# A change to a kernel

A Trainium2 kernel in raw Bass. Each change is traced through the code before it is run; then its result is given, and at the end why.

## The inputs

From the reference program:

~~~python
D_MODEL = 1024
BATCH = 1
SEQ = 256
DEPTH = 2
DEC_BATCH = 8
DEC_SEQ = 1
PAST_LEN = 2048
PAGE_SIZE = 128
D_MIX = D_MODEL
W_A = D_MIX // 4
G_A = 4
CONV_A = 31
W_B = D_MIX // 2
H_B = 4
DH_B = W_B // H_B
CONV_B = 4
MLSTM_CHUNK = 64
W_C = D_MIX // 4
H_C = 4
DH_C = W_C // H_C
CONV_C = 4
RG_C = 8.0
D_IN = 2 * W_A + 2 * W_B + 2 * W_C
SPLITS = [W_A, 2 * W_A, 2 * W_A + W_B, 2 * W_A + 2 * W_B, 2 * W_A + 2 * W_B + W_C]
D_FF = 11 * D_MODEL // 4
N_EXPERTS = 8
TOP_K = 2
D_FF_EXPERT = D_FF // 2
N_DENSE = (DEPTH + 1) // 2
N_MOE = DEPTH // 2
NORM_EPS = 1e-6
LN_EPS = 1e-5
kernel_name = 'hymba_conformer_mlstm_rglru_moe_step'
~~~

The reference program's inputs, by name, type and shape:

~~~text
x_prompt: float32 [1, 256, 1024]
x_sample: float32 [8, 1, 1024]
state_conv_a: float32 [2, 8, 30, 256]
state_conv_b: float32 [2, 8, 3, 512]
state_mlstm_C: float32 [2, 8, 4, 128, 128]
state_mlstm_n: float32 [2, 8, 4, 128]
state_mlstm_m: float32 [2, 8, 4]
state_conv_c: float32 [2, 8, 3, 256]
state_rglru_h: float32 [2, 8, 256]
norm_mix_g: float32 [2, 1024]
w_in: float32 [2, 1024, 2048]
conv_a_w: float32 [2, 31, 256]
conv_a_b: float32 [2, 256]
ln_a_g: float32 [2, 256]
ln_a_b: float32 [2, 256]
conv_b_w: float32 [2, 4, 512]
conv_b_b: float32 [2, 512]
w_q: float32 [2, 4, 128, 128]
w_k: float32 [2, 4, 128, 128]
w_v: float32 [2, 4, 128, 128]
w_ig: float32 [2, 1536, 4]
b_ig: float32 [2, 4]
w_fg: float32 [2, 1536, 4]
b_fg: float32 [2, 4]
gn_b_g: float32 [2, 512]
skip_b: float32 [2, 512]
conv_c_w: float32 [2, 4, 256]
conv_c_b: float32 [2, 256]
w_ra: float32 [2, 4, 64, 64]
b_ra: float32 [2, 256]
w_ix: float32 [2, 4, 64, 64]
b_ix: float32 [2, 256]
lam: float32 [2, 256]
w_out: float32 [2, 1024, 1024]
norm_ffn_g: float32 [2, 1024]
w_gate: float32 [1, 1024, 2816]
w_up: float32 [1, 1024, 2816]
w_down: float32 [1, 2816, 1024]
w_router: float32 [1, 1024, 8]
b_router: float32 [1, 8]
we_gate: float32 [1, 8, 1024, 1408]
we_up: float32 [1, 8, 1024, 1408]
we_down: float32 [1, 8, 1408, 1024]
norm_final_g: float32 [1024]
~~~

## The kernel

This version passes the check below. Parts that the changes do not touch are left out, as marked.

~~~python
from contextlib import ExitStack
import numpy as np
import concourse.bass as bass
from concourse import mybir
F32, F32R, BF16 = mybir.dt.float32, mybir.dt.float32r, mybir.dt.bfloat16
I32, U32 = mybir.dt.int32, mybir.dt.uint32
ALU, ACT, AX = mybir.AluOpType, mybir.ActivationFunctionType, mybir.AxisListType
P = 128
D = 1024
KT = D // P
TP, NB = 256, 8
T = TP + NB
# ... lines 13 to 15 left out
H = 4
# ... lines 17 to 22 left out
PB = 512
FGW = [512, 512, 384]
NEG = -1.0e30
RA, RB, RC, RN = 34, 31, 40, 5
PN0 = 0
PA0 = KT * RN
PC0 = PA0 + 2 * 2 * RA
PEND = PC0 + 2 * 2 * RC
# ... lines 31 to 50 left out
FIRST_UNIT = [sum(len(g[4]) for g in GROUPS[:i]) for i in range(len(GROUPS) + 1)]
# ... lines 52 to 75 left out
def build(nc, a, out):
    ctx = ExitStack()
    with ctx:
# ... lines 79 to 94 left out
        prm = sb("prm", [P, PEND])
        prmB = sb("prmB", [P, 4, 2 * RB])
        SA = sb("SA", [P, 2, 2 * NB * 30])
        c8 = sb("c8", [P, 2, 2, 2])
        m0 = sb("m0", [H, 2, NB])
        bg = sb("bg", [H, 2, 2])
# ... lines 101 to 108 left out
        before = sb("before", [P, P], BF16)
# ... lines 110 to 119 left out
        vT = sb("vT", [P, H, T], where=mix)
# ... lines 121 to 124 left out
        cb = sb("cb", [P, H, T], where=mix)
        xcp = sb("xcp", [P, 2, 3 + T], where=mix)
        xcv = sb("xcv", [P, 2, T], where=mix)
        gg = sb("gg", [P, 2, T], where=mix)
        ra = sb("ra", [P, 2, T], where=mix)
        ix = sb("ix", [P, 2, T], where=mix)
# ... lines 131 to 143 left out
        rows = sb("rows", [H, 7, T], where=mix)
# ... lines 145 to 217 left out
        ps = ctx.enter_context(nc.psum_tensor("ps", [P, 8, PB], F32))
# ... lines 219 to 222 left out
        S = {n: sem(n) for n in (
# ... lines 224 to 226 left out
            "pads", "copied", "mix_w", "ga_in", "sga_done", "apad_done", "gg_in", "gg_done", "sz_done",
            "diag_b", "cb_ps", "cb_done", "xcv_done", "v1_ones", "conv_a_done",
            "fold_ps", "gw_done", "wk_scaled", "gw_zero", "ri_ps", "ri_done", "rg_act", "rg_dve", "rg_sqrt", "rg_done",
            "lna_ps", "lna_xm", "lna_sq", "lna_rt", "lna_inv", "lna_wide", "lna_done",
            "q_ps", "k_ps", "v_ps", "q_out", "k_out", "v_out", "g_ps", "gate_f", "gate_ln", "rows_done",
            "kt_ps", "vt_ps", "ktok_done", "v1_done", "ct_dve", "em_done", "R_ps", "R_dve", "E_done", "dec_done",
            "s_ps", "P_done", "gcol_done", "vg_done", "cp_ps", "cp_out", "nq_ps", "nq_out", "num_ps", "var_done", "sd_done", "h_norm", "hT_ps", "sk_done",
            "cs_in", "split_hi", "split_lo", "spread", "cs_dec", "outer_ps", "cs_new", "cs_out", "Qm_done",
            "y_f32", "plane_ps", "plane_sum", "yb_done", "y_hi", "y_lo", "stored", "y_stored",
# ... lines 236 to 241 left out
        def A_(l, r, i):
            c = PA0 + i * 2 * RA + l * RA + r
            return prm[:, c:c + 1]
        def N_(k, r):
            c = PN0 + k * RN + r
            return prm[:, c:c + 1]
        def C_(l, r, i, n=1):
            c = PC0 + i * 2 * RC + l * RC + r
            return prm[:, c:c + n]
        def B_(l, r, i, n=1):
            c = l * RB + r
            return prmB[:, i, c:c + n]
# ... lines 254 to 257 left out
        def bank(b, w=PB, p=P):
            return ps[0:p, b, 0:w]
        def token_rows(j, half, m):
            return bank((4 if half else 1) + j, PB, m)
        def rg_temp(k):
            return wq[:, :, :, :].rearrange("p a b c -> p (a b c)")[:, 2 * T * k:2 * T * (k + 1)].rearrange("p (i t) -> p i t", i=2)
# ... lines 264 to 278 left out
        def _(sp):
            def parameters():
                for dst, src in ((prm[:, PA0:PEND], a["columns"][:, PA0:PEND]), (prmB[:, :, :], a["columns_b"]), (SA[:, :, :], a["state_a"]),
                                 (m0[:, :, :], a["state_m"]), (bg[:, :, :], a["gate_bias"])):
# ... lines 283 to 333 left out
        def _(pe):
            def norm(n):
                pe.wait_ge(S["norm_sq"], n + 1)
                for k in range(KT):
                    last = pe.matmul(bank(4, T), ones[:, :], n32[:, k, :], start=(k == 0), stop=(k == KT - 1))
                last.then_inc(S["norm_ps"], 1)
            def route_logits(half):
# ... lines 341 to 343 left out
                for k in range(4 * half, 4 * half + 4):
                    last = pe.matmul(bank(0, T, NE), wrt[:, k, :], xT[:, k, :], start=(k == 0), stop=(k == KT - 1))
# ... lines 346 to 363 left out
            def group(G, xhi, xlo, units=None, tiles=None):
# ... lines 365 to 372 left out
                for j in range(len(ks)) if units is None else units:
# ... lines 374 to 378 left out
                    hi, lo = unit(whi, u, len(ks[j]), w), unit(low, u, len(ks[j]), w)
                    for i in range(w // P) if tiles is None else tiles:
                        o = bank(4 * half + i, T)
                        for k, kx in enumerate(ks[j]):
# ... lines 383 to 385 left out
                            pe.matmul(o, hi[:, k, c], h_k, start=first, stop=False)
                            pe.matmul(o, hi[:, k, c], l_k, start=False, stop=False)
                            last = pe.matmul(o, lo[:, k, c], h_k, start=False, stop=end)
# ... lines 389 to 396 left out
            def warm_up(count, b):
                for _ in range(count):
                    pe.matmul(bank(b, TP), ident[:, :], ident[:, :].rearrange("p (o c) -> p o c", o=1).to_broadcast([P, 2, P]), start=True, stop=True)
            def conv(b, i, weights, src, state):
                o = bank(b + i, T)
# ... lines 402 to 419 left out
            def conv_b(l):
                pe.wait_ge(free[1], freed(20 * l + 1))
                pe.wait_ge(S["diag_b"], l + 1)
                for i in range(H):
                    if i == 3:
                        pe.wait_ge(S["gw_done"], l + 1)
                    last = conv(4, i, 4 * i, xbp, B_(l, 7, i, 24).rearrange("p (b k) -> p k b", k=3))
# ... lines 427 to 429 left out
            def mixer_gates(l):
                pe.wait_ge(S["cb_done"], l + 1)
                for t, src in enumerate((xbp[:, :, 3:3 + T], cb[:, :, :])):
                    for h in range(H):
                        w = gw[:, (1 - t) * H + h, :, :].rearrange("p g x -> p (g x)")[:, 0:36]
                        last = pe.matmul(bank(4, T, 36), w, src[:, h, :], start=(t == 0 and h == 0), stop=(t == 1 and h == H - 1))
                last.then_inc(S["g_ps"], 1)
            def mixer_products(l):
                pe.wait_ge(free[0], freed(20 * l + 2))
                for h in range(H):
                    last = pe.matmul(bank(h, T), wq[:, 0, h, :], cb[:, h, :], start=True, stop=True)
                last.then_inc(S["q_ps"], 1)
                pe.wait_ge(S["gate_f"], 3 * (l + 1))
                for h in range(H):
                    last = pe.matmul(bank(4 + h, T), wq[:, 1, h, :], cb[:, h, :], start=True, stop=True)
                last.then_inc(S["k_ps"], 1)
                pe.wait_ge(S["q_out"], l + 1)
                for h in range(H):
                    last = pe.matmul(bank(h, T), wq[:, 2, h, :], xbp[:, h, 3:3 + T], start=True, stop=True)
# ... lines 449 to 451 left out
                for g in range(2):
                    for i in range(2):
                        last = pe.matmul(bank(4 + 2 * g + i, T), wr[:, g, i, :], xcv[:, i, :], start=True, stop=True)
                last.then_inc(S["ri_ps"], 1)
            def mixer_broadcast(l):
                pe.wait_ge(S["v_out"], l + 1)
                pe.wait_ge(S["rows_done"], l + 1)
                for h in range(H):
                    pe.matmul(bank(h, T), ident[0:H, h:h + 1].to_broadcast([H, P]), rows[:, 4, :], start=True, stop=True)
                for j, (t0, n) in enumerate(TILES):
                    for r, row in enumerate((5, 3, 4) if j == 2 else (5, 3)):
                        c = COLS0 + (2 * j + r) * H
                        last = pe.transpose(ps[0:n, 3, c:c + H], rows[:, row, t0:t0 + n], ident[0:H, 0:H])
                last.then_inc(S["R_ps"], 1)
            def mixer_keys_turned(l):
                pe.wait_ge(S["ri_done"], 4 * (l + 1))
# ... lines 468 to 471 left out
            def mixer_values_turned(l):
                pe.wait_ge(S["ktok_done"], 3 * (l + 1))
                for j, (t0, n) in enumerate(TILES):
                    for h in range(H):
                        last = pe.transpose(ps[0:n, 4 + j, h * P:(h + 1) * P], vT[:, h, t0:t0 + n], ident[:, :])
# ... lines 477 to 492 left out
            def lna_mean(l):
                pe.wait_ge(S["conv_a_done"], 3 * (l + 1))
                pe.wait_ge(S["v1_done"], 3 * l + 2)
                for i in range(2):
                    last = pe.matmul(bank(4 + i, T), gmean[:, :], ac[:, i, :], start=True, stop=True)
# ... lines 498 to 514 left out
            def mixer_numerator(l):
                pe.wait_ge(S["lna_xm"], l + 1)
                pe.wait_ge(S["v1_done"], 3 * (l + 1))
                pe.wait_ge(S["nq_out"], l + 1)
# ... lines 519 to 527 left out
            def mixer_turn_back(l):
# ... lines 529 to 533 left out
                last.then_inc(S["hT_ps"], 1)
# ... lines 535 to 541 left out
            def sample_outers(l, r, b):
                pe.wait_ge(S["spread"], 3 * l + r + 1)
                pe.wait_ge(S["split_lo"], 2 * (l + 1))
                if r == 0:
                    pe.wait_ge(S["cp_out"], l + 1)
                    pe.wait_ge(S["yb_done"], l + 1)
# ... lines 548 to 551 left out
                for h in range(H):
                    last = pe.matmul(bank(b + h, ROUND[r] * (P + 2)), ks[0:ROWS, h * P:(h + 1) * P], spread_rows(r)[:, :, h, :], start=True, stop=True)
# ... lines 554 to 633 left out
            def expert(it, odd=False, last=False):
# ... lines 635 to 637 left out
                def into_hidden(c, b):
                    _, g, k0, kt, w = EU[c]
                    ready(c)
                    hi, lo = high_slot(odd, c)[:, 0:kt * w].rearrange("p (k c) -> p k c", k=kt), unit(low, c, kt, w)
                    for k in range(kt):
                        pe.matmul(bank(b, w), ehi[:, k0 + k, :], hi[:, k, :], start=(k0 + k == 0), stop=False)
                        pe.matmul(bank(b, w), ehi[:, k0 + k, :], lo[:, k, :], start=False, stop=False)
                        last = pe.matmul(bank(b, w), elo[:, k0 + k, :], hi[:, k, :], start=False, stop=(k0 + k == KT - 1))
                    last.then_inc(used, 1)
                def down(c):
                    _, g, k0, kt, w = EU[c]
                    ready(c)
                    hi, lo = high_slot(odd, c)[:, 0:kt * w].rearrange("p (k c) -> p k c", k=kt), unit(low, c, kt, w)
                    for k in range(kt):
                        t = k0 + k
                        for half in range(2):
                            s = slice(half * PB, (half + 1) * PB)
                            fh, fl = fhi[:, g % 2, t - 4 * g, :], flo[:, g % 2, t - 4 * g, :]
                            pe.matmul(bank(4 + half), fh, hi[:, k, s], start=(t == 0), stop=False)
                            pe.matmul(bank(4 + half), fh, lo[:, k, s], start=False, stop=False)
                            last = pe.matmul(bank(4 + half), fl, hi[:, k, s], start=False, stop=(t == 10))
# ... lines 659 to 738 left out
            for j, (t0, n) in enumerate(TILES):
                for half in range(2):
                    pe.wait_ge(S["last_y"], 2 if j else half + 1)
                    last = pe.matmul(bank(LAST_BANKS[j] + half, PB, n), pickT[:, t0:t0 + n], ysb[:, half * PB:(half + 1) * PB], start=True, stop=True)
                last.then_inc(S["last_ps"], 1)
        @block.scalar
        def _(act):
            steps = [0]
            def step(ins):
                steps[0] += 1
                ins.then_inc(S["act_step"], 1)
            def settle():
                act.wait_ge(S["act_step"], steps[0])
            act.dma_start(prm[:, PN0:PA0], a["columns"][:, PN0:PA0]).then_inc(S["gain_in"], 16)
            act.dma_start(xT[:, 0:4, :], a["x"][:, 0:4, :]).then_inc(S["x0_in"], 16)
            act.dma_start(xT[:, 4:8, :], a["x"][:, 4:8, :]).then_inc(S["x1_in"], 16)
            def hi(u):
                n = UNITS[u][3] * len(UNITS[u][4])
                act.wait_ge(raw_in[u % NRAW], landed(u))
                if u >= NHI:
                    act.wait_ge(used, u - NHI + 1)
                act.activation(whi[:, u % NHI, 0:n], raw[:, u % NRAW, 0:n], ACT.Copy).then_inc(hi_done, 1)
            def norm_high(n, half):
# ... lines 762 to 765 left out
                for k in range(4 * half, 4 * half + 4):
                    last = act.activation(normed(n, k, nhi), xT[:, k, :], ACT.Copy, scale=N_(k, NORM_ROW[n]))
# ... lines 768 to 772 left out
            def norm_root(n):
                act.wait_ge(S["norm_ps"], n + 1)
                act.activation(rstd[:, 0, :], bank(4, T), ACT.Sqrt, scale=1.0 / D, bias=EPS).then_inc(S["norm_rt"], 1)
            act.wait_ge(S["const_done"], 2)
            act.activation(spare[0:1, 0:1], ones[0:1, 0:1], ACT.Copy)
            def parameters_out():
                act.wait_ge(S["lam_abs"], 1)
                act.activation(lam_t[:, 1, :], lam_t[:, 0, :], ACT.Exp, scale=-1.0).then_inc(S["lam_exp"], 1)
            def layer(l):
                U = FIRST_UNIT[20 * l]
# ... lines 783 to 786 left out
                hi(U)
                if l == 0:
                    act.wait_ge(S["x1_in"], 16)
                    norm_high(0, 1)
                    hi(U + 1)
                else:
                    hi(U + 1)
                    norm_high(2, 1)
                norm_square(2 * l)
                hi(U + 2)
                norm_root(2 * l)
                hi(U + 3)
                if l == 0:
                    parameters_out()
                act.wait_ge(S["ga_in"], l + 1)
                act.activation(sga[:, :, :], sga[:, :, :], ACT.Sigmoid).then_inc(S["sga_done"], 1)
                act.wait_ge(S["mix_w"], 16 * MIX_DMAS * (l + 1))
                wk = wg[:, :, :].rearrange("p (h j) g -> p h j g", j=3)[:, :, 1, :]
                act.activation(wk, wk, ACT.Copy, scale=float(P) ** -0.5).then_inc(S["wk_scaled"], 1)
                hi(U + 4)
                hi(U + 5)
                if l == 0:
                    act.wait_ge(S["gw_zero"], 1)
                act.wait_ge(S["fold_ps"], l + 1)
                act.activation(gw[:, :, :, 0:H], ps[:, 7, FOLD0:FOLD0 + 4 * H * H].rearrange("p (c g x) -> p c g x", c=2 * H, g=2),
                               ACT.Copy).then_inc(S["gw_done"], 1)
                act.wait_ge(S["cb_ps"], l + 1)
# ... lines 814 to 848 stand in the diff
                act.activation(gs[:, :], cols[0:NB, 2, 0, :], ACT.Exp).then_inc(S["em_done"], 1)
                act.activation(gk[:, 1, :], gk[:, 0, :], ACT.Exp).then_inc(S["em_done"], 1)
                act.wait_ge(S["R_dve"], 3 * (l + 1))
                act.activation(dec[:, :, 0, :], ps[:, 0:4, TP:T], ACT.Exp).then_inc(S["dec_done"], 1)
                for h in range(H):
                    act.activation(E[:, h, 0:TP], E[:, h, 0:TP], ACT.Exp, bias=cols[:, 0, 0, h:h + 1])
                    last = act.activation(E[:, h, TP:384], E[:, h, TP:384], ACT.Exp, bias=cols[:, 1, 0, h:h + 1])
                last.then_inc(S["E_done"], 1)
                act.wait_ge(S["nq_ps"], l + 1)
                act.wait_ge(S["em_done"], 4 * (l + 1))
                for h in range(H):
                    act.activation(nq[:, h, :], ps[32 * h:32 * h + NB, 7, 0:P + 1], ACT.Copy, scale=gk[:, 1, h:h + 1])
                act.activation(qk[:, :, :], ps[0:NB, 7, QK0:QK0 + H * NB].rearrange("p (h b) -> p h b", h=H), ACT.Copy).then_inc(S["nq_out"], 1)
                act.wait_ge(S["v1_ones"], l + 1)
                act.wait_ge(S["vt_ps"], l + 1)
                for j in range(2):
                    act.activation(v1[:, j, :, 0:P], ps[:, 4 + j, :].rearrange("p (h c) -> p h c", h=H), ACT.Copy).then_inc(S["v1_done"], 1)
                act.activation(v1[0:NB, 2, :, P], gs[:, :], ACT.Copy)
# ... lines 867 to 877 stand in the diff
                act.wait_ge(S["R_ps"], l + 1)
                act.activation(vs[0:NB, :, P + 1], v1[0:NB, 2, :, P], ACT.Copy)
                act.activation(vs[0:NB, :, 0:P + 1], v1[0:NB, 2, :, :], ACT.Copy).then_inc(S["split_hi"], 1)
                act.activation(ks[0:NB, :], ktok[0:NB, 2, :], ACT.Copy).then_inc(S["split_hi"], 1)
                for j, (m, n) in enumerate(((2, P), (1, NB))):
                    act.wait_ge(S["lna_inv"], 2 * l + j + 1)
                    planes = slice(2 * j, 2 * j + m)
                    act.activation(lw[0:n, planes, :, :], lv[0:n, planes, :].rearrange("p j (c o) -> p j c o", o=1).to_broadcast([n, m, 4, 64]), ACT.Copy).then_inc(S["lna_wide"], 1)
                act.wait_ge(S["gcol_done"], l + 1)
                act.wait_ge(S["v1_done"], 3 * (l + 1))
                for h in range(H):
                    for c in range(2):
                        last = act.activation(vg[:, h, c, :], v1[:, c, h, :], ACT.Copy, scale=gcol[:, h, c:c + 1])
                last.then_inc(S["vg_done"], 1)
                act.activation(vs[64:64 + NB, :, 0:P + 1], v1[0:NB, 2, :, :], ACT.Copy).then_inc(S["split_hi"], 1)
                act.activation(ks[32:32 + NB, :], ktok[0:NB, 2, :], ACT.Copy).then_inc(S["split_hi"], 1)
                hi(U + 8)
                def spread(r):
                    for b in range(ROUND[r]):
                        last = act.activation(spread_rows(r)[:, b, :, :], vs[0:ROWS, :, :].bitcast(F32), ACT.Copy, scale=own[0:ROWS, 3 * r + b:3 * r + b + 1])
                    last.then_inc(S["spread"], 1)
                def decay(r, heads_):
                    for h in heads_:
                        for b in range(3 * r, 3 * r + ROUND[r]):
                            last = act.activation(Cs[:, h, b, :], Cs[:, h, b, :], ACT.Copy, scale=dec[:, h, 0, b:b + 1])
                    if heads_[-1] == H - 1:
                        last.then_inc(S["cs_dec"], 1)
                act.wait_ge(S["s_ps"], 4 * (l + 1))
                act.wait_ge(S["Qm_done"], 4 * (l + 1))
                act.wait_ge(S["split_hi"], 4 * (l + 1))
                act.wait_ge(S["split_lo"], 2 * l + 1)
                spread(0)
# ... lines 910 to 917 stand in the diff
                last.then_inc(S["y_f32"], 1)
                for h in range(H):
                    last = act.activation(cb[:, h, :], cb[:, h, :], ACT.Copy, scale=B_(l, 6, h))
                last.then_inc(S["sk_done"], 1)
                act.wait_ge(used, U + 8)
                act.wait_ge(S["y_f32"], l + 1)
                act.activation(nhi[:, 0:2, :], ac[:, :, :], ACT.Copy).then_inc(S["y_hi"], 1)
                act.wait_ge(S["rg_done"], l + 1)
# ... lines 926 to 932 stand in the diff
                decay(0, (2, 3))
                act.wait_ge(S["yb_done"], l + 1)
                act.activation(nhi[:, 2:6, :], cb[:, :, :], ACT.Copy).then_inc(S["y_hi"], 1)
                hi(U + 10)
                spread(1)
                decay(2, (0, 1, 2, 3))
                act.wait_ge(S["outer_ps"], 3 * l + 1)
                spread(2)
                hi(U + 11)
            layer(0)
            norm_high(1, 0)
            hi(12)
            hi(13)
            norm_high(1, 1)
            norm_square(1)
            hi(14)
            norm_root(1)
            for g in range(6):
                u, n = 12 + 4 * g, GROUPS[6 + 2 * g][3] // P
                hi(u + 3)
                hi(u + 4)
                act.wait_ge(free[0], freed(6 + 2 * g))
                act.activation(sg[:, 0:n, :], sg[:, 0:n, :], ACT.Silu).then_inc(S["silu_done"], 1)
                hi(u + 5)
                hi(u + 6)
                act.wait_ge(free[1], freed(7 + 2 * g))
                act.activation(hhi[:, 4 * g:4 * g + n, :], sg[:, 0:n, :], ACT.Copy).then_inc(S["hhi_done"], 1)
            for u in range(39, 48):
                hi(u)
# ... lines 962 to 967 left out
            def take_turned(it):
                first = isinstance(it, int) and it == 0
                for half in range(2):
# ... lines 971 to 975 left out
                    for k in range(4 * half, 4 * half + 4):
                        last = act.activation(ehi[:, k, :], ps[:, b, (k % 4) * P:(k % 4 + 1) * P], ACT.Copy, scale=N_(k, NORM_ROW[3]))
# ... lines 978 to 986 left out
            act.activation(spare[0:1, 1:2], ones[0:1, 0:1], ACT.Sqrt)
            act.wait_ge(S["stored"], 16 * STORES * DEPTH)
            act.wait_ge(S["lg_ps"], 1)
            act.activation(row8[:, :], bank(0, T, NE), ACT.Copy).then_inc(S["row_out"], 1)
            act.wait_ge(S["ms_done"], 1)
            act.activation(rcol[:, 0:3], ms[:, :], ACT.Sqrt, bias=EPS).then_inc(S["norm_rt"], 1)
            act.wait_ge(S["col_done"], 1)
            for half in range(2):
                c = slice(half * PB, (half + 1) * PB)
                for j, (_, n) in enumerate(TILES):
                    act.activation(xn[0:n, j, c], token_rows(j, half, n), ACT.Copy, scale=rcol[0:n, j:j + 1]).then_inc(S["xn_done"], 1)
            def expert(it, odd=False, last=False):
# ... lines 999 to 1002 left out
                def silu(g, c):
# ... lines 1004 to 1006 left out
                    act.activation(sgm[:, 0:FGW[g]], bank(2 * (g % 2), FGW[g]), ACT.Silu).then_inc(S["sgm_done"], 1)
                def f_high(g, b):
                    act.wait_ge(S["fT_ps"], it * 3 + g + 1)
                    w = FGW[g]
                    act.activation(fhi[:, g % 2, 0:w // P, :], bank(b, w).rearrange("p (k c) -> p k c", k=w // P), ACT.Copy).then_inc(S["fhi_done"], 1)
# ... lines 1012 to 1035 left out
                if last:
                    act.wait_ge(S["pickT_ps"], 1)
                    act.activation(pickT[:, :], bank(6, T), ACT.Copy).then_inc(S["pickT_out"], 1)
# ... lines 1039 to 1044 left out
            act.activation(gt[:, :, 1:2], gt[:, :, 0:1], ACT.Exp).then_inc(S["gate_exp"], 1)
            expert(0)
            def last_rows(it):
                act.wait_ge(used, it * NU + ND)
                for half in range(2):
                    act.activation(ysb[:, half * PB:(half + 1) * PB], bank(4 + half), ACT.Copy).then_inc(S["last_y"], 1)
# ... lines 1051 to 1065 left out
            for j, (_, n) in enumerate(TILES):
                act.wait_ge(S["fin_ms"], j + 1)
                act.activation(rcol[0:n, j:j + 1], ms[0:n, j:j + 1], ACT.Sqrt, bias=EPS).then_inc(S["fin_rt"], 1)
        @block.vector
        def _(dve):
            steps = [0]
            def step(ins):
                steps[0] += 1
                ins.then_inc(S["dve_step"], 1)
            def settle(back=0):
                dve.wait_ge(S["dve_step"], steps[0] - back)
            def lo(u):
                _, _, _, w, ks = UNITS[u]
                dve.wait_ge(hi_done, u + 1)
                split_low(dve, u, slice(0, len(ks) * w)).then_inc(lo_done, 1)
# ... lines 1081 to 1096 left out
            def conv_b_diagonals(l):
                if l == 1:
                    dve.wait_ge(used, FIRST_UNIT[20])
                for i in range(H):
                    for j in range(CB):
                        last = dve.tensor_scalar(diag[:, 4 * i + j, :], ident[:, :], B_(l, j, i), None, ALU.mult)
                last.then_inc(S["diag_b"], 1)
            def conv_c(l):
                for j in range(CC):
                    for i in range(2):
                        if j == 0:
                            step(dve.tensor_scalar(xcv[:, i, 0:TP], xcp[:, i, 0:TP], C_(l, 0, i), C_(l, 4, i), ALU.mult, ALU.add))
                        else:
                            settle(1)
                            step(dve.scalar_tensor_tensor(xcv[:, i, 0:TP], xcp[:, i, j:j + TP], C_(l, j, i), xcv[:, i, 0:TP], ALU.mult, ALU.add))
                k = CC - 1
                pv = lambda i: smp[:, 96 * i:96 * i + NB * k].rearrange("p (b k) -> p b k", k=k)
                for i in range(2):
                    wv = C_(l, 0, i, k).rearrange("p (o k) -> p o k", o=1).to_broadcast([P, NB, k])
                    step(dve.tensor_tensor(pv(i), C_(l, 16, i, 24).rearrange("p (b k) -> p b k", k=k), wv, ALU.mult))
                for i in range(2):
                    step(dve.tensor_scalar(xcv[:, i, TP:T], xcp[:, i, k + TP:k + T], C_(l, 3, i), C_(l, 4, i), ALU.mult, ALU.add))
# ... lines 1119 to 1122 left out
                return dve.tensor_tensor(xcv[:, :, TP:T], xcv[:, :, TP:T], red[:, 0:2, :], ALU.add)
            def samples_conv_a(l):
                k = CA - 1
                for i in range(2):
                    pv = smp[:, 0:NB * k].rearrange("p (b k) -> p b k", k=k)
                    c = PA0 + i * 2 * RA + l * RA
                    wv = prm[:, c:c + k].rearrange("p (o k) -> p o k", o=1).to_broadcast([P, NB, k])
# ... lines 1130 to 1137 left out
            def parameters_out():
                dve.wait_ge(S["prm_in"], 16 * PRM_DMAS)
                dve.wait_ge(S["const_done"], 2)
                lam = prm[:, PC0:PEND].rearrange("p (i l r) -> p i l r", i=2, l=2)[:, :, :, 7]
                L = [lam_t[:, k, :] for k in range(6)]
                lam4 = lambda t: t.rearrange("p (i l) -> p i l", i=2)
                dve.scalar_tensor_tensor(lam4(L[0]), lam, -1.0, lam, ALU.mult, ALU.max).then_inc(S["lam_abs"], 1)
                step(dve.tensor_scalar(lam4(L[5]), lam, 0.0, None, ALU.min))
                conv_b_diagonals(0)
                dve.wait_ge(S["lam_exp"], 1)
                step(dve.tensor_scalar(L[2], L[1], 2.0, None, ALU.add))
                settle()
                step(dve.reciprocal(L[2], L[2]))
                settle()
                step(dve.tensor_tensor(L[1], L[1], L[2], ALU.mult))
                settle()
                step(dve.tensor_tensor(L[3], L[1], L[1], ALU.mult))
                settle()
                step(dve.tensor_scalar(L[4], L[3], 1.0 / 17, None, ALU.mult))
                for n in (15, 13, 11, 9, 7, 5, 3):
                    settle()
                    step(dve.scalar_tensor_tensor(L[4], L[4], 1.0 / n, L[3], ALU.add, ALU.mult))
                settle()
                step(dve.scalar_tensor_tensor(L[4], L[4], 1.0, L[1], ALU.add, ALU.mult))
# ... lines 1162 to 1169 stand in the diff
                    norm_low(0, 0)
                    lo(U)
                norm_low(2 * l, 1)
                if l == 0:
                    lo(U + 1)
                lo(U + 2)
                norm_rms(2 * l)
                lo(U + 3)
                if l == 0:
                    parameters_out()
                dve.wait_ge(used, U + 2)
                if l == 1:
                    conv_b_diagonals(l)
                dve.wait_ge(S["pads"], 8 * l + 3)
                settle()
                scaled(sga[:, :, :], 2, 2).then_inc(S["ga_in"], 1)
                scaled(apad[:, :, 30:30 + T], 0, 2).then_inc(free[0], 1)
                dve.wait_ge(S["sga_done"], l + 1)
                dve.wait_ge(free[0], freed(20 * l))
                dve.tensor_tensor(apad[:, :, 30:30 + T], apad[:, :, 30:30 + T], sga[:, :, :], ALU.mult).then_inc(S["apad_done"], 1)
                lo(U + 4)
                lo(U + 5)
                dve.wait_ge(used, U + 4)
# ... lines 1193 to 1195 left out
                tmp, sq = rg_temp(0), rg_temp(1)
# ... lines 1197 to 1210 left out
                dve.wait_ge(used, U + 6)
                scaled(gg[:, :, :], 2, 2).then_inc(S["gg_in"], 1)
# ... lines 1213 to 1217 left out
                r = lambda k, c=slice(0, T): rows[:, k, c]
                pr, sa = slice(0, TP), slice(TP, T)
                dve.wait_ge(S["gate_f"], 3 * (l + 1))
                step(dve.tensor_scalar(r(6), r(1), 0.0, None, ALU.min))
                dve.wait_ge(S["gate_ln"], l + 1)
                settle()
                step(dve.tensor_tensor(r(6), r(6), r(2), ALU.subtract))
                settle()
                step(dve.memset(r(2, pr), 0.0))
                step(dve.tensor_tensor(r(2, sa), r(6, sa), m0[:, l, :], ALU.add))
                step(dve.tensor_tensor_scan(r(3, pr), r(6, pr), r(0, pr), 0.0, ALU.add, ALU.max))
                settle(1)
                step(dve.tensor_tensor_scan(r(1, pr), r(6, pr), r(2, pr), 0.0, ALU.add, ALU.add))
                step(dve.tensor_tensor(r(3, sa), r(2, sa), r(0, sa), ALU.max))
                settle()
                step(dve.tensor_tensor(r(4, pr), r(1, pr), r(3, pr), ALU.subtract))
                step(dve.tensor_tensor(r(5, pr), r(0, pr), r(1, pr), ALU.subtract))
                step(dve.tensor_tensor(r(4, sa), r(2, sa), r(3, sa), ALU.subtract))
                dve.tensor_tensor(r(5, sa), r(0, sa), r(3, sa), ALU.subtract).then_inc(S["rows_done"], 1)
                lo(U + 6)
                dve.wait_ge(S["R_ps"], l + 1)
                dve.tensor_copy(cols[:, 0:2, 0:2, :], ps[:, 3, COLS0:COLS0 + 4 * H].rearrange("p (j r h) -> p j r h", j=2, r=2)).then_inc(S["ct_dve"], 1)
                dve.tensor_copy(cols[0:NB, 2, 0:2, :], ps[0:NB, 3, COLS0 + 4 * H:COLS0 + 6 * H].rearrange("p (r h) -> p r h", r=2)).then_inc(S["ct_dve"], 1)
                dve.tensor_copy(gk[:, 0, :], ps[0:NB, 3, COLS0 + 6 * H:COLS0 + 7 * H]).then_inc(S["ct_dve"], 1)
                mask = tri[:, :, :].to_broadcast([P, H, P])
                dve.tensor_tensor(E[:, :, 0:P], ps[:, 0:4, 0:P], mask, ALU.add).then_inc(S["R_dve"], 1)
# ... lines 1244 to 1255 stand in the diff
                dve.wait_ge(S["em_done"], 4 * (l + 1))
                eye = ident[0:NB, 0:NB].rearrange("p (o b) -> p o b", o=1).to_broadcast([NB, H, NB])
                step(dve.tensor_tensor(qk[:, :, :], qk[:, :, :], eye, ALU.mult))
                settle()
                step(dve.tensor_reduce(gk[:, 2, :], qk[:, :, :], AX.X, ALU.add))
                dve.wait_ge(S["gcol_done"], l + 1)
                for h in range(H):
                    dve.wait_ge(S["s_ps"], 4 * l + h + 1)
                    last = dve.tensor_tensor(E[:, h, :], E[:, h, :], ps[:, h, 0:384], ALU.mult)
# ... lines 1265 to 1270 stand in the diff
                h0 = prm[:, PC0:PEND].rearrange("p (i l r) -> p i l r", i=2, l=2)[:, :, l, 8:16]
                step(dve.tensor_tensor(xcv[:, :, TP:T], ra[:, :, TP:T], h0, ALU.mult))
                for i in range(2):
# ... lines 1274 to 1285 stand in the diff
                    step(dve.scalar_tensor_tensor(nq[:, h, :], v1[0:NB, 2, h, :], gk[:, 2, h:h + 1], nq[:, h, :], ALU.mult, ALU.add))
                dve.wait_ge(S["split_hi"], 4 * l + 1)
# ... lines 1288 to 1293 stand in the diff
                def numerators(j, h):
                    if j == 2:
                        return nq[:, h, :]
                    return ps[:, 4 + 2 * j + h // 2, (h % 2) * (P + 1):(h % 2 + 1) * (P + 1)]
                dve.wait_ge(S["pads"], 8 * (l + 1))
                settle()
                dve.wait_ge(S["num_ps"], l + 1)
                for j in (2, 0, 1):
                    n = TILES[j][1]
                    if j == 2:
                        den, dst = nq[:, :, P], inv[0:n, j, :]
                        low_ = cols[0:n, j, 2, :]
                    else:
                        den = ps[:, 4 + 2 * j:6 + 2 * j, 0:2 * (P + 1)].rearrange("p b (h c) -> p b h c", h=2)[:, :, :, P]
                        dst = inv[:, j, :].rearrange("p (b h) -> p b h", b=2)
                        low_ = cols[:, j, 2, :].rearrange("p (b h) -> p b h", b=2)
                    step(dve.scalar_tensor_tensor(dst, den, -1.0, low_, ALU.mult, ALU.max))
                    settle()
                    step(dve.tensor_tensor(dst, dst, den, ALU.max))
                for j in (2, 0, 1):
                    n = TILES[j][1]
                    for h in range(H):
# ... lines 1316 to 1322 left out
                step(dve.reciprocal(inv[:, :, :], inv[:, :, :]))
                settle()
                step(dve.tensor_tensor(hr[:, :, :], inv[:, :, :], inv[:, :, :], ALU.mult))
                settle()
                dve.tensor_tensor(hr[:, :, :], hr[:, :, :], mv[:, :, :, 1], ALU.mult).then_inc(S["var_done"], 1)
                dve.wait_ge(S["sd_done"], l + 1)
                step(dve.reciprocal(hr[:, :, :], hr[:, :, :]))
                settle()
                step(dve.tensor_tensor(hr[:, :, :], hr[:, :, :], inv[:, :, :], ALU.mult))
                settle()
                for j, (_, n) in enumerate(TILES):
                    for h in range(H):
                        last = dve.tensor_scalar(ht[0:n, j, h * P:(h + 1) * P], numerators(j, h)[:, 0:P], mv[0:n, j, h, 0:1], hr[0:n, j, h:h + 1],
                                                 ALU.subtract, ALU.mult)
                last.then_inc(S["h_norm"], 1)
                dve.wait_ge(S["gg_done"], l + 1)
                dve.tensor_tensor(gg[:, :, :], gg[:, :, :], xcv[:, :, :], ALU.mult).then_inc(S["rg_done"], 1)
                lo(U + 8)
                dve.wait_ge(used, U + 8)
                dve.wait_ge(S["v_out"], l + 1)
                scaled(vT[:, :, :], 0, 4).then_inc(free[0], 1)
                dve.wait_ge(S["y_hi"], 3 * l + 1)
# ... lines 1345 to 1359 stand in the diff
                    dve.wait_ge(S["cs_dec"], 2 * l + r // 2 + 1)
                    dve.wait_ge(S["outer_ps"], 3 * l + r + 1)
                    new = ps[:, b:b + H, 0:ROUND[r] * (P + 2)].rearrange("p h (b c) -> p h b c", b=ROUND[r])[:, :, :, 0:P + 1]
                    dve.tensor_tensor(Cs[:, :, round_of(r), :], Cs[:, :, round_of(r), :], new, ALU.add).then_inc(S["cs_new"], 1)
                sample_states(0, 4)
                lo(U + 10)
                dve.wait_ge(S["outer_ps"], 3 * l + 2)
                for h in range(H):
                    for b in range(3, 6):
                        o = (b - 3) * (P + 2)
                        last = dve.scalar_tensor_tensor(Cs[:, h, b, :], Cs[:, h, b, :], dec[:, h, 0, b:b + 1], ps[:, 4 + h, o:o + P + 1], ALU.mult, ALU.add)
                last.then_inc(S["cs_new"], 1)
                lo(U + 11)
                dve.wait_ge(used, U + 10)
                dve.tensor_tensor(xT[:, 0:4, :], xT[:, 0:4, :], ps[:, 0:4, 0:T], ALU.add).then_inc(free[0], 1)
                if l == 0:
                    lo(12)
                    sample_states(2, 0)
                    norm_low(1, 0)
                    lo(13)
                else:
# ... lines 1381 to 1386 left out
                if l == 0:
                    dve.wait_ge(used, U + 12)
                    dve.tensor_tensor(xT[:, 4:8, :], xT[:, 4:8, :], ps[:, 4:8, 0:T], ALU.add).then_inc(free[1], 1)
                else:
                    for i in range(3):
                        dve.wait_ge(S["plane_ps"], i + 1)
                        dve.tensor_tensor(xT[:, 4 + i, :], xT[:, 4 + i, :], bank(4 + i, T), ALU.add).then_inc(S["plane_sum"], 1)
                    dve.wait_ge(used, U + 12)
                    dve.tensor_tensor(xT[:, 7, :], xT[:, 7, :], bank(7, T), ALU.add).then_inc(free[1], 1)
# ... lines 1396 to 1403 left out
            for g in range(6):
                u, n = 12 + 4 * g, GROUPS[6 + 2 * g][3] // P
                lo(u + 2)
# ... lines 1407 to 1413 left out
                lo(u + 3)
                dve.wait_ge(S["silu_done"], g + 1)
                step(dve.tensor_tensor(sg[:, 0:n, :], sg[:, 0:n, :], rstd[:, :, :].to_broadcast([P, n, T]), ALU.mult))
                lo(u + 4)
                lo(u + 5)
# ... lines 1419 to 1423 left out
            for g in range(2):
                for u in (range(38, 44), range(44, 48))[g]:
                    lo(u)
                if g == 1:
                    norm_low(2, 0)
                    lo(48)
                dve.wait_ge(used, 42 + 6 * g)
                dve.tensor_tensor(xT[:, 4 * g:4 * g + 4, :], xT[:, 4 * g:4 * g + 4, :], ps[:, 4 * g:4 * g + 4, 0:T], ALU.add).then_inc(free[g], 1)
            lo(49)
# ... lines 1433 to 1530 left out
            def expert(it, odd=False, last=False):
# ... lines 1532 to 1535 left out
                def product(g, c):
# ... lines 1537 to 1540 left out
                    dve.tensor_tensor(hm[:, g % 2, 0:FGW[g]], sgm[:, 0:FGW[g]], bank(2 * (g % 2) + 1, FGW[g]), ALU.mult).then_inc(S["hm_done"], 1)
                def f_low(g, b):
                    w = FGW[g]
                    dve.wait_ge(S["fhi_done"], it * 3 + g + 1)
                    dve.tensor_tensor(flo[:, g % 2, 0:w // P, :], bank(b, w).rearrange("p (k c) -> p k c", k=w // P),
# ... lines 1546 to 1601 left out
        def _(pool):
            steps = [0]
            def step(ins):
                steps[0] += 1
                ins.then_inc(S["pool_step"], 1)
            def settle(back=0):
                pool.wait_ge(S["pool_step"], steps[0] - back)
# ... lines 1609 to 1639 left out
            def layer(l):
# ... lines 1641 to 1665 left out
                pool.wait_ge(S["cp_out"], l + 1)
# ... lines 1667 to 1670 left out
                pool.dma_start(out["new_h"][l], xcv[:, :, 255:264]).then_inc(S["stored"], 16)
# ... lines 1672 to 1684 left out
            gains = prm[:, PN0:PA0].rearrange("p (k r) -> p k r", r=RN)[:, :, NORM_ROW[3]:NORM_ROW[3] + 1].to_broadcast([P, KT, NE])
# ... lines 1686 to 1690 left out
            with nc.allow_non_contiguous_dma(reason="rows of the states"):
# ... lines 1692 to 1726 left out
def laid_out(inputs):
# ... lines 1728 to 1742 left out
    out["gate_bias"] = np.stack([f["b_ig"].T, f["b_fg"].T], 2)
# ... lines 1744 to 1784 left out
def kernel(**inputs):
# ... lines 1786 to 1789 left out
    ins = {n[3:]: nc.dram_tensor(n, t.shape, F32, kind="ExternalInput").ap() for n, t in arrays.items()}
    outs = {n: nc.dram_tensor("out_" + n, shape, F32, kind="ExternalOutput").ap() for n, shape in STORED.items()}
# ... lines 1792 to 1794 left out
~~~

## The check

Each version is built for the chip and then run in the instruction-level simulator with its race detector on. The run must end, and the outputs must be finite and agree with the reference within bounds. A version can fail by a data race, a semaphore race, a deadlock, NaN or inf, wrong values, a read of memory that it has not written, or a refusal by the build. The simulator fills memory that was never written with NaN and refuses most reads of bytes that still belong to an earlier tile.

## Change 1, to the kernel above

~~~diff
--- before.py
+++ after.py
@@ -814,35 +814,34 @@
                 for i in range(H):
                     last = act.activation(cb[:, i, :], bank(4 + i, T), ACT.Silu, bias=B_(l, 4, i))
                 last.then_inc(S["cb_done"], 1)
+                act.preload_act_table(ACT.Gelu_apprx_tanh)
                 hi(U + 6)
+                act.wait_ge(S["gg_in"], l + 1)
+                act.activation(gg[:, :, :], gg[:, :, :], ACT.Gelu_apprx_tanh).then_inc(S["gg_done"], 1)
+                act.preload_act_table(ACT.Exp)
                 act.wait_ge(S["g_ps"], l + 1)
                 act.wait_ge(S["pads"], 8 * (l + 1))
+                act.activation(rows[:, 2, :], ps[32:32 + H, 4, 0:T], ACT.Abs, bias=bg[:, l, 1:2]).then_inc(S["gate_f"], 1)
                 act.activation(rows[:, 1, :], ps[32:32 + H, 4, 0:T], ACT.Identity, bias=bg[:, l, 1:2]).then_inc(S["gate_f"], 1)
-                act.activation(rows[:, 2, :], ps[32:32 + H, 4, 0:T], ACT.Abs, bias=bg[:, l, 1:2]).then_inc(S["gate_f"], 1)
+                act.wait_ge(S["gate_f"], 3 * l + 1)
+                step(act.activation(rows[:, 2, :], rows[:, 2, :], ACT.Exp, scale=-1.0))
                 act.activation(rows[:, 0, :], ps[0:H, 4, 0:T], ACT.Identity, bias=bg[:, l, 0:1]).then_inc(S["gate_f"], 1)
-                act.wait_ge(S["gate_f"], 3 * l + 2)
-                step(act.activation(rows[:, 2, :], rows[:, 2, :], ACT.Exp, scale=-1.0))
                 settle()
                 act.activation(rows[:, 2, :], rows[:, 2, :], ACT.Ln, bias=1.0).then_inc(S["gate_ln"], 1)
+                act.preload_act_table(ACT.Exp)
                 act.wait_ge(S["k_ps"], l + 1)
                 act.activation(kT[:, :, :], ps[:, 4:8, 0:T], ACT.Copy, scale=float(P) ** -0.5).then_inc(S["k_out"], 1)
                 act.wait_ge(S["v_ps"], l + 1)
                 act.activation(vT[:, :, :], ps[:, 0:4, 0:T], ACT.Copy).then_inc(S["v_out"], 1)
                 act.wait_ge(S["ri_ps"], l + 1)
                 for i in range(2):
-                    act.activation(ra[:, i, :], bank(4 + i, T), ACT.Sigmoid, bias=C_(l, 5, i)).then_inc(S["ri_done"], 1)
+                    act.activation(ra[:, i, :], bank(4 + i, T), ACT.Tanh, scale=0.5, bias=C_(l, 5, i)).then_inc(S["ri_done"], 1)
                 for i in range(2):
-                    act.activation(ix[:, i, :], bank(6 + i, T), ACT.Sigmoid, bias=C_(l, 6, i)).then_inc(S["ri_done"], 1)
+                    act.activation(ix[:, i, :], bank(6 + i, T), ACT.Tanh, scale=0.5, bias=C_(l, 6, i)).then_inc(S["ri_done"], 1)
+                hi(U + 7)
                 act.wait_ge(S["kt_ps"], l + 1)
                 for j, (_, n) in enumerate(TILES):
                     act.activation(ktok[0:n, j, :], ps[0:n, 4 + j, :], ACT.Copy).then_inc(S["ktok_done"], 1)
-                act.wait_ge(S["ri_done"], 4 * (l + 1))
-                tmp = rg_temp(0)
-                for i in range(2):
-                    act.activation(tmp[:, i, :], ra[:, i, :], ACT.Tanh, scale=c8[:, 1, i, l:l + 1]).then_inc(S["rg_act"], 1)
-                act.wait_ge(S["rg_act"], 4 * l + 2)
-                for i in range(2):
-                    act.activation(ra[:, i, :], ra[:, i, :], ACT.Exp, scale=c8[:, 0, i, l:l + 1]).then_inc(S["rg_act"], 1)
                 act.wait_ge(S["ct_dve"], 3 * (l + 1))
                 act.activation(cols[:, 0:2, 2, :], cols[:, 0:2, 1, :], ACT.Exp, scale=-1.0).then_inc(S["em_done"], 1)
                 act.activation(cols[0:NB, 2, 2, :], cols[0:NB, 2, 1, :], ACT.Exp, scale=-1.0).then_inc(S["em_done"], 1)
@@ -867,11 +866,18 @@
                 for h in range(H):
                     last = act.activation(v1[0:NB, 2, h, 0:P], ps[0:NB, 6, h * P:(h + 1) * P], ACT.Copy, scale=gs[:, h:h + 1])
                 last.then_inc(S["v1_done"], 1)
-                act.wait_ge(S["rg_dve"], l + 1)
-                act.activation(tmp, tmp, ACT.Sqrt).then_inc(S["rg_sqrt"], 1)
+                act.wait_ge(S["ri_done"], 4 * (l + 1))
+                tmp = rg_temp(0)
+                for i in range(2):
+                    act.activation(tmp[:, i, :], ra[:, i, :], ACT.Tanh, scale=c8[:, 1, i, l:l + 1], bias=c8[:, 1, i, l:l + 1]).then_inc(S["rg_act"], 1)
+                act.wait_ge(S["rg_act"], 4 * l + 2)
+                for i in range(2):
+                    act.activation(ra[:, i, :], ra[:, i, :], ACT.Exp, scale=c8[:, 0, i, l:l + 1], bias=c8[:, 0, i, l:l + 1]).then_inc(S["rg_act"], 1)
+                act.preload_act_table(ACT.Sqrt)
                 act.wait_ge(S["lna_xm"], l + 1)
                 act.activation(sga[:, :, :], ac[:, :, :], ACT.Square).then_inc(S["lna_sq"], 1)
-                hi(U + 7)
+                act.wait_ge(S["rg_dve"], l + 1)
+                act.activation(tmp, tmp, ACT.Sqrt, scale=0.25).then_inc(S["rg_sqrt"], 1)
                 act.wait_ge(S["lna_ps"], 3 * l + 2)
                 act.activation(lv[:, 0:2, :], ps[:, 0, 0:8].rearrange("p (j c) -> p j c", j=2), ACT.Sqrt, bias=LN_EPS).then_inc(S["lna_rt"], 1)
                 act.activation(lv[0:NB, 2, :], ps[0:NB, 1, 8:12], ACT.Sqrt, bias=LN_EPS).then_inc(S["lna_rt"], 1)
@@ -910,8 +916,7 @@
                 decay(0, (0, 1))
                 act.wait_ge(S["var_done"], l + 1)
                 act.activation(hr[:, :, :], hr[:, :, :], ACT.Sqrt, bias=LN_EPS).then_inc(S["sd_done"], 1)
-                act.wait_ge(S["gg_in"], l + 1)
-                act.activation(gg[:, :, :], gg[:, :, :], ACT.Gelu_apprx_tanh).then_inc(S["gg_done"], 1)
+                act.preload_act_table(ACT.Silu)
                 act.wait_ge(S["lna_done"], l + 1)
                 for i in range(2):
                     last = act.activation(ac[:, i, :], ac[:, i, :], ACT.Silu, scale=A_(l, 32, i), bias=A_(l, 33, i))
@@ -926,7 +931,7 @@
                 act.activation(nhi[:, 6:8, :], gg[:, :, :], ACT.Copy).then_inc(S["y_hi"], 1)
                 hi(U + 9)
                 act.wait_ge(free[0], freed(20 * l + 3))
-                act.activation(vT[:, :, :], vT[:, :, :], ACT.Sigmoid).then_inc(S["sz_done"], 1)
+                act.activation(vT[:, :, :], vT[:, :, :], ACT.Tanh, scale=0.5).then_inc(S["sz_done"], 1)
                 act.wait_ge(S["cp_ps"], l + 1)
                 act.wait_ge(S["h_norm"], l + 1)
                 act.activation(Cp[:, :, :], ps[:, 4:8, T:T + P + 1], ACT.Copy).then_inc(S["cp_out"], 1)
@@ -1162,8 +1167,12 @@
                 settle()
                 step(dve.scalar_tensor_tensor(L[4], L[4], -2.0, L[5], ALU.mult, ALU.add))
                 settle()
-                for kind, f in ((0, 8.0), (1, -8.0)):
+                for kind, f in ((0, 4.0), (1, -4.0)):
                     step(dve.tensor_scalar(c8[:, kind, :, :], lam4(L[4]), f, None, ALU.mult))
+                gate_bias = prm[:, PC0:PEND].rearrange("p (i l r) -> p i l r", i=2, l=2)[:, :, :, 5:7]
+                step(dve.tensor_scalar(gate_bias, gate_bias, 0.5, None, ALU.mult))
+                out_scale = prmB[:, :, :].rearrange("p i (l r) -> p i l r", l=2)[:, :, :, 5:7]
+                step(dve.tensor_scalar(out_scale, out_scale, 0.5, None, ALU.mult))
             def layer(l):
                 U = FIRST_UNIT[20 * l]
                 if l == 0:
@@ -1244,12 +1253,8 @@
                 dve.tensor_copy(E[:, :, P:TP], ps[:, 0:4, P:TP]).then_inc(S["R_dve"], 1)
                 dve.tensor_tensor(E[:, :, TP:384], ps[:, 0:4, P:TP], mask, ALU.add).then_inc(S["R_dve"], 1)
                 dve.wait_ge(S["ri_done"], 4 * (l + 1))
-                step(dve.tensor_tensor(ix[:, :, :], ix[:, :, :], xcv[:, :, :], ALU.mult))
+                step(dve.scalar_tensor_tensor(ix[:, :, :], ix[:, :, :], 1.0, xcv[:, :, :], ALU.add, ALU.mult))
                 conv_a_taps(1)
-                dve.wait_ge(S["rg_act"], 4 * (l + 1))
-                step(dve.tensor_tensor(sq, ra[:, :, :], ra[:, :, :], ALU.mult))
-                settle()
-                dve.scalar_tensor_tensor(tmp, sq, 1.0, tmp, ALU.add, ALU.mult).then_inc(S["rg_dve"], 1)
                 dve.wait_ge(S["E_done"], l + 1)
                 dve.tensor_copy(gcol[:, :, :], E[:, :, :].rearrange("p h (c k) -> p h c k", k=P)[:, :, 1:3, P - 1]).then_inc(S["gcol_done"], 1)
                 dve.wait_ge(S["nq_out"], l + 1)
@@ -1265,6 +1270,10 @@
                 last.then_inc(S["P_done"], 1)
                 dve.wait_ge(S["lna_ps"], 3 * l + 1)
                 dve.tensor_tensor(ac[:, :, :], ac[:, :, :], ps[:, 4:6, 0:T], ALU.subtract).then_inc(S["lna_xm"], 1)
+                dve.wait_ge(S["rg_act"], 4 * (l + 1))
+                step(dve.tensor_tensor(sq, ra[:, :, :], ra[:, :, :], ALU.mult))
+                settle()
+                dve.scalar_tensor_tensor(tmp, sq, 1.0, tmp, ALU.add, ALU.mult).then_inc(S["rg_dve"], 1)
                 dve.wait_ge(S["rg_sqrt"], l + 1)
                 step(dve.tensor_tensor(ix[:, :, :], ix[:, :, :], tmp, ALU.mult))
                 settle()
@@ -1274,12 +1283,10 @@
                     step(dve.tensor_tensor_scan(xcv[:, i, 0:TP], ra[:, i, 0:TP], ix[:, i, 0:TP], 0.0, ALU.mult, ALU.add))
                 settle(2)
                 step(dve.tensor_tensor(xcv[:, :, TP:T], xcv[:, :, TP:T], ix[:, :, TP:T], ALU.add))
-                lo(U + 7)
                 for k in range(2):
                     dve.wait_ge(S["lna_rt"], 2 * l + k + 1)
                     v = lv[:, 0:2, :] if k == 0 else lv[0:NB, 2, :]
                     dve.reciprocal(v, v).then_inc(S["lna_inv"], 1)
-                dve.wait_ge(S["nq_out"], l + 1)
                 dve.wait_ge(S["v1_done"], 3 * (l + 1))
                 settle()
                 for h in range(H):
@@ -1288,6 +1295,7 @@
                 dve.tensor_tensor(vs[32:32 + NB, :, 0:P + 1], v1[0:NB, 2, :, :], vs[0:NB, :, 0:P + 1].bitcast(F32), ALU.subtract).then_inc(S["split_lo"], 1)
                 dve.wait_ge(S["split_hi"], 4 * l + 2)
                 dve.tensor_tensor(ks[64:64 + NB, :], ktok[0:NB, 2, :], ks[0:NB, :].bitcast(F32), ALU.subtract).then_inc(S["split_lo"], 1)
+                lo(U + 7)
                 dve.wait_ge(S["lna_ps"], 3 * (l + 1))
                 dve.tensor_tensor(ac[:, :, :], ac[:, :, :], ps[:, 2:4, 0:T], ALU.mult).then_inc(S["lna_done"], 1)
                 ht = E[:, :, :].rearrange("p h c -> p (h c)").rearrange("p (t c) -> p t c", t=3)
@@ -1345,15 +1353,14 @@
                 dve.tensor_tensor(nlo[:, 0:2, :], ac[:, :, :], nhi[:, 0:2, :].bitcast(F32), ALU.subtract).then_inc(S["y_lo"], 1)
                 dve.wait_ge(S["y_hi"], 3 * l + 2)
                 dve.tensor_tensor(nlo[:, 6:8, :], gg[:, :, :], nhi[:, 6:8, :].bitcast(F32), ALU.subtract).then_inc(S["y_lo"], 1)
+                dve.wait_ge(S["hT_ps"], l + 1)
+                dve.wait_ge(S["sk_done"], l + 1)
+                for h in range(H):
+                    step(dve.scalar_tensor_tensor(cb[:, h, :], bank(4 + h, T), B_(l, 5, h), cb[:, h, :], ALU.mult, ALU.add))
+                settle()
+                dve.wait_ge(S["sz_done"], l + 1)
+                dve.scalar_tensor_tensor(cb[:, :, :], vT[:, :, :], 1.0, cb[:, :, :], ALU.add, ALU.mult).then_inc(S["yb_done"], 1)
                 lo(U + 9)
-                dve.wait_ge(S["hT_ps"], l + 1)
-                dve.wait_ge(S["cp_out"], l + 1)
-                dve.wait_ge(S["sk_done"], l + 1)
-                for h in range(H):
-                    step(dve.scalar_tensor_tensor(cb[:, h, :], bank(4 + h, T), B_(l, 5, h), cb[:, h, :], ALU.mult, ALU.add))
-                settle()
-                dve.wait_ge(S["sz_done"], l + 1)
-                dve.tensor_tensor(cb[:, :, :], cb[:, :, :], vT[:, :, :], ALU.mult).then_inc(S["yb_done"], 1)
                 dve.wait_ge(S["y_hi"], 3 * l + 3)
                 dve.tensor_tensor(nlo[:, 2:6, :], cb[:, :, :], nhi[:, 2:6, :].bitcast(F32), ALU.subtract).then_inc(S["y_lo"], 1)
                 def sample_states(r, b):
~~~

### Trace

1. Hunks in order.
- ACT 814-848: adds `preload_act_table` calls; moves the Gelu on `gg` (`gg_in`, `gg_done`) up; reorders the three `gate_f` writes from bank 4; `ra`, `ix` become Tanh with scale 0.5; `hi(U + 7)` moves up; the `rg_act` block leaves.
- ACT 867-877: the `rg_act` block lands after `v1_done`, with `c8` as bias too; Sqrt on `tmp` moves after the Square, scale 0.25.
- ACT 910-917: Gelu removed.
- ACT 926-932: `vT` Tanh for Sigmoid.
- DVE 1162: `c8` factors halved; `prm` rows 5:7 of the C block and `prmB` rows 5:7 halved in place.
- DVE 1244: `ix` becomes (ix+1)·xcv; the `rg_dve` block leaves.
- DVE 1265: that block lands after `lna_xm`.
- DVE 1274: `lo(U + 7)` and a second `nq_out` wait removed.
- DVE 1288: `lo(U + 7)` lands after `split_lo`.
- DVE 1353: the `cb` block moves before `lo(U + 9)`; the `cp_out` wait is removed.

2. Arithmetic. Sigmoid(x+b) = (1+tanh(x/2+b/2))/2, and `C_(l,5)`, `C_(l,6)` are halved for both layers once. With t the tanh, 4L·t+4L = 8L·sigmoid, so the Exp and the negated Tanh agree with the old values. `ix` is now doubled, and sqrt(0.25·tmp) halves it back. For `cb`: both terms carry `B_(l,5)` or `B_(l,6)`, each halved, and (t+1) restores the factor. The views fit: 2·RC·2 = 160 columns, 2·RB = 62. Row 7 (`lam`, conv state) is untouched. Values agree, as far as the printed users of rows 5 and 6 go.

3. Are the in-place halvings ordered before their readers? They follow the `prm_in` wait and are `step`s; the `settle()` after `wait_ge(pads, 8l+3)` covers them before `ga_in` is raised. ACT waits `ga_in >= 1` before any `C_(0,5,i)`, `c8` or `B_(0,6,h)` read. Closed by that `settle()`.

4. `gate_f`. New order: Abs to row 2 (inc 1), Identity to row 1 (inc 2), wait `3l+1`, Exp on row 2, Identity to row 0 (inc 3). For l=0 the wait is 1, for l=1 it is 4; all increments come from ACT, whose queue the Trainium skill's "PSUM — Partial Sum Buffer" page calls strict FIFO, and the Abs is the first of the three. DVE and PE still wait for 3(l+1).

5. The early Gelu. DVE raises `gg_in` after `used >= U+6`, which needs `hi(U+5)`, `lo(U+5)`, both earlier. Can DVE reach that line without `gate_f`? Its `gate_f` wait stands after `gg_in`. Lines 1197-1210 are left out. PE order between group units U+4..U+5 and `mixer_gates` is left out too; the units need nothing printed that ACT does after the Gelu. No cycle shows.

6. `hi(U + 7)` earlier. It waits for `raw_in` and `used >= U+8-NHI`. `hi(U+6)` passes right after `cb_done` needing `U+7-NHI`; `hi(U+5)` runs before `used` reaches U+6 and `hi(U+3)` needs only early units. NHI is left out. `hi(U+8)` in the passing code runs before ACT's later `used >= U+8` wait and before `y_hi`, and units U+8 on read the mixer output, so U+9-NHI <= U+8. The tight case would be `hi(U+7)` needing `used >= U+7`, unit U+6, with NHI = 1. But `hi(U+6)` and `hi(U+7)` feed the `z` group read at `scaled(vT, 0, 4)`, and `hi(U+8)` precedes `y_hi`. ACT runs `hi(U)` to `hi(U+2)` before `norm_root`. With NHI >= 2 the need is `used >= U+6`, already met at `gg_in`. `hi(U+8)` sits before `spread(0)` while the z group uses banks 0-3 after the scores, which points to NHI >= 3. No deadlock follows from printed lines.

7. `lo(U + 7)` later. It now follows `split_hi >= 4l+2`, raised by ACT after `lna_rt`, needing `lna_ps 3l+2`. In the old code `lo(U+7)` already came after `hi(U+7)`, itself just before that wait; the shift adds `lna_rt`, `v1_done`, `split_hi`. A cycle needs PE unit U+7 ahead of the `lna_ps 3l+2` matmul. The z group fills banks 0-3, while `lna_ps 3l+2` uses banks 0, 1 and `lna_ps 3l+3` banks 2:4, read by DVE at `lna_done` after the new `lo`; the group therefore comes later. `hi(U+8)` on ACT follows those `split_hi` increments. No cycle.

8. The moved `rg` chain. ACT: `rg_act` after `v1_done` 3; then waits `lna_xm`, Square, waits `rg_dve`, Sqrt. DVE: `lna_xm`, waits `rg_act 4(l+1)`, `rg_dve`, waits `rg_sqrt`. `rg_act` needs `vt_ps`, `nq_ps`, which `lna_mean` already needs through `v1_done 3l+2`. Acyclic. `tmp`, `sq` alias `wq`; the writes now come later than `ri_done`, after all `wq` reads by `mixer_products`. The `ix` step is settled by the later `settle()` calls. The `wq` reload for layer 1 is left out; the last `tmp` read by DVE has not moved. The dropped `nq_out` wait repeats one earlier on DVE with the same value.

9. The removed `cp_out` wait. DVE now reads `bank(4 + h, T)`, columns 0:264, all 128 partitions, after `hT_ps`, `sk_done`. ACT reads `ps[:, 4:8, T:T+P+1]`, columns 264:393 of the same banks, in `act.activation(Cp...).then_inc(cp_out)`. Does anything else order these? DVE's earlier waits: `y_hi 3l+2` is raised by the `nhi[:, 6:8]` copy, which precedes `hi(U+9)`, the `vT` Tanh and the `Cp` copy on ACT. `sk_done` is earlier still. `sz_done` is waited only after the four PSUM reads, and also precedes the `Cp` copy. In the other direction, the `Cp` copy waits `cp_ps`, `h_norm`, `free[0]`; `free[0]` at `freed(20l+3)` comes from `scaled(vT)`, before the DVE reads. `yb_done` is waited after `decay(0, (2, 3))`, past the copy. Through PE: `hT_ps` comes from `mixer_turn_back`, whose waits are left out; the old explicit DVE wait on `cp_out` beside `hT_ps` shows the author's ordering lay there, and `sample_outers` waits `cp_out` itself at r == 0. On the printed lines the two reads are unordered, first at l=0.

10. Is read against read harmful? The same PSUM page states that ScalarE and VectorE on one bank × quadrant collide, reads against reads and disjoint columns included. The timing is close: after `free[0]`, ACT does `nhi[:, 6:8]`, `hi(U+9)`, a Tanh over 1056 columns, then the copy, while DVE starts its four bank reads after `y_hi 3l+2` and `nlo`. Moving the block ahead of `lo(U+9)` also drops the `hi_done U+10` wait, bringing it nearer.

11. Other users of `cp_out`: Pool still waits for it; PE's `sample_outers` waits both `cp_out` and `yb_done` before overwriting banks 4-7. The `preload_act_table` name is new; the Trainium skill does not say whether the builder accepts it.

12. Weighing. Arithmetic, `gate_f` counts and the `rg` chain close; deadlock suspicions in steps 5-7 have no printed support. The remaining fault is step 9: DVE's `scalar_tensor_tensor` on banks 4-7 and ACT's `Cp` copy from the same banks lose their only printed order. The forecast is a PSUM bank conflict in layer 0, unless the unprinted `mixer_turn_back` waits on `cp_out`.

Verdict before the run: it fails with a data race (chance of passing: 25 in 100).

### Result

The version failed with a data race.

~~~text
PsumBankConflict: PSUM bank conflict (core 0): DVE READ(ps) and the earlier PE WRITE(ps) both use PSUM bank 4, partitions 0-31, and nothing orders them: the earlier instruction is PE instruction #575 and engine DVE is only synchronized with PE instructions through #573.
Prior Instruction I-1252 :  PE Matmult out=[dt.float32@ps_set+2312:[[4096, 128], [1, 129]]] in=[dt.float32@vg_set+129:[[1032, 128], [1, 129]], dt.float32@ktok_set+512:[[1536, 128], [1, 128]]] start_tensor_calc=False stop_tensor_calc=True tile_size=(128, 128) tile_position=(0, 0) 
Current Instruction I-7940 : DVE TensorScalarPtr wait:S[sk_done]>=1 out=[dt.float32@cb_set:[[1056, 128], [1, 264]]] in=[dt.float32@ps_set+2048:[[4096, 128], [1, 264]], dt.float32@prmB_set+5:[[248, 128], [1, 1]], dt.float32@cb_set:[[1056, 128], [1, 264]]] op0=AluOpType.mult reverse0=False op1=AluOpType.add reverse1=False apply_transpose=False is_tensor_scalar_addr=False is_scalar_tensor_tensor=True is_tensor_tensor_scan=False negate_second_output=False  update:S[dve_step]++1
~~~

## Trying a fix

Step 9 found the removed `cp_out` wait. The message shows its producer side: PE #575 writes bank 4 from column 264 (2312 - 2048), while DVE I-7940 is ordered only through #573. Restoring `cp_out` orders DVE after both writer and ACT reader; `cp_ps` would cover only the writer.

~~~diff
--- before.py
+++ after.py
@@ -1355,4 +1355,5 @@
                 dve.tensor_tensor(nlo[:, 6:8, :], gg[:, :, :], nhi[:, 6:8, :].bitcast(F32), ALU.subtract).then_inc(S["y_lo"], 1)
                 dve.wait_ge(S["hT_ps"], l + 1)
+                dve.wait_ge(S["cp_out"], l + 1)
                 dve.wait_ge(S["sk_done"], l + 1)
                 for h in range(H):
~~~

ACT raises `cp_out` after its `Cp` copy, which waited for `cp_ps`, so neither PE's writes nor ACT's reads remain open against the four DVE reads. The new risk is a cycle, since the wait now precedes `lo(U + 9)`. ACT's `hi(U + 9)` needs only earlier units, and #575 likely follows the turn-back directly, so a cycle is unlikely. A hidden fault, above all in layer 1's reload of `wq`, weighs more. Chance of passing: 84 in 100.

The patched version passed the check.

The pass confirms that `cp_out` closes the reported pair and that waiting for it ahead of `lo(U + 9)` makes no cycle in the simulator; the patched version was not run on a chip. The patch cures the fault: DVE's four reads now come after the writes behind `cp_ps` and after all that ACT's queue holds up to its `Cp` copy, `hi(U + 9)` and the Tanh included. The forecast guessed at left-out lines for `hi(U + 9)` and the PE order; the other hunks were not tested alone.

## Why change 1 failed

The rule comes from the Trainium skill's "PSUM — Partial Sum Buffer" page: two engines on one bank × quadrant need ordering, even at disjoint columns. Before the change the order was transitive: ACT waited for `cp_ps`, copied `Cp` and raised `cp_out`, and DVE waited for that. By that page a run on a chip goes wrong if the accesses overlap in time: `PSUM_COLLISION`, status 1004, mostly wrong read data (not run).

The trace in hindsight. Right line, different pair: step 9 decided it by finding the removed `cp_out` wait, but blamed ACT's `Cp` read and missed the PE write behind `cp_ps`. The ACT pair went unreported; the patched version orders it with the same wait.

Step 10 is false in "after `free[0]`, ACT does `nhi[:, 6:8]`, `hi(U+9)`": both precede ACT's `free[0]` wait; only the Tanh and the copy follow it.

Steps 5 to 9 rested partly on left-out lines, step 6 on a guessed NHI. The result shows that `hT_ps` does not cover the writes behind `cp_ps`. The patched version keeps every hunk apart from the one removed wait, the later place of `lo(U + 9)` included, which settles the deadlock, arithmetic and `preload_act_table` doubts in the simulator.

To carry over. When a wait before a PSUM access is removed, follow the semaphore back through the waits of the engine that raises it, and list every access by another engine to the same bank × quadrant that the chain ordered, PE writes to other columns included.
